# A change to a kernel

A Trainium2 kernel in Tile. Each change is traced through the code before it is run; then its result is given, and at the end why.

## The inputs

From the reference program:

~~~python
D_MODEL = 1024
BATCH = 1
SEQ = 2048
DEPTH = 1
DEC_BATCH = 8
DEC_SEQ = 8
PAST_LEN = 16384
PAGE_SIZE = 128
N_MIXERS = 4
NH = 4
GROUP_WIDTH = D_MODEL // N_MIXERS
HEAD_DIM = GROUP_WIDTH // NH
MIX_WIDTH = N_MIXERS * GROUP_WIDTH
D_FF = 4 * D_MODEL
EPS = 1e-6
RWKV_R_W = 32
RWKV_R_A = 32
RWKV_R_G = 64
RWKV_GN_EPS = 64e-5
GLA_R = 16
GLA_CHUNK = 16
GLA_GATE_NORM = 16.0
DN_CONV = 4
DN_CHUNK = 64
SSM_STATE = 128
SSM_GROUPS = 2
SSM_CONV = 4
SSM_CHUNK = 64
SSM_XBC = GROUP_WIDTH + 2 * SSM_GROUPS * SSM_STATE
RWKV_SIZES = (GROUP_WIDTH, GROUP_WIDTH, GROUP_WIDTH, RWKV_R_W, RWKV_R_A, RWKV_R_G)
GLA_SIZES = (GROUP_WIDTH, GROUP_WIDTH, GROUP_WIDTH, GROUP_WIDTH, GLA_R)
DN_SIZES = (3 * GROUP_WIDTH, GROUP_WIDTH, NH, NH)
SSM_SIZES = (GROUP_WIDTH, SSM_XBC, NH)
RWKV_COLS = sum(RWKV_SIZES)
GLA_COLS = sum(GLA_SIZES)
DN_COLS = sum(DN_SIZES)
SSM_COLS = sum(SSM_SIZES)
IN_SIZES = (RWKV_COLS, GLA_COLS, DN_COLS, SSM_COLS)
P_TOTAL = sum(IN_SIZES)
F32 = jnp.float32
~~~

The reference program's inputs, by name, type and shape:

~~~text
x_prompt: float32 [1, 2048, 1024]
x_sample: float32 [8, 8, 1024]
state_rwkv_shift: float32 [1, 8, 896]
state_rwkv_wkv: float32 [1, 8, 4, 64, 64]
state_gla: float32 [1, 8, 4, 64, 64]
state_dn_conv: float32 [1, 8, 3, 768]
state_dn: float32 [1, 8, 4, 64, 64]
state_ssm_conv: float32 [1, 8, 3, 768]
state_ssm: float32 [1, 8, 4, 64, 128]
c_prompt: float32 [1, 1024]
c_sample: float32 [8, 1024]
ada_w: float32 [1, 1024, 6144]
ada_b: float32 [1, 6144]
norm1_w: float32 [1, 1024]
norm2_w: float32 [1, 1024]
w_in: float32 [1, 1024, 3996]
w_out: float32 [1, 1024, 1024]
w_up: float32 [1, 1024, 4096]
w_down: float32 [1, 4096, 1024]
rwkv_mu: float32 [1, 896]
rwkv_w0: float32 [1, 256]
rwkv_w2: float32 [1, 32, 256]
rwkv_a0: float32 [1, 256]
rwkv_a2: float32 [1, 32, 256]
rwkv_g2: float32 [1, 64, 256]
rwkv_k_k: float32 [1, 256]
rwkv_k_a: float32 [1, 256]
rwkv_r_k: float32 [1, 256]
rwkv_ln_w: float32 [1, 256]
rwkv_ln_b: float32 [1, 256]
gla_gk_w2: float32 [1, 16, 256]
gla_gk_b: float32 [1, 256]
gla_norm_w: float32 [1, 256]
dn_conv_w: float32 [1, 4, 768]
dn_A_log: float32 [1, 4]
dn_dt_bias: float32 [1, 4]
dn_norm_w: float32 [1, 256]
ssm_conv_w: float32 [1, 4, 768]
ssm_conv_b: float32 [1, 768]
ssm_dt_bias: float32 [1, 4]
ssm_A_log: float32 [1, 4]
ssm_D: float32 [1, 4]
ssm_norm_w: float32 [1, 256]
final_norm_w: float32 [1024]
~~~

## The kernel

This version passes the check below. Parts that the changes do not touch are left out, as marked.

~~~python
import math
from contextlib import ExitStack
import numpy as np
import concourse.bass as bass
import concourse.tile as tile
from concourse import mybir
F32 = mybir.dt.float32
F32R = mybir.dt.float32r
U8 = mybir.dt.uint8
AF = mybir.ActivationFunctionType
ALU = mybir.AluOpType
AX = mybir.AxisListType
D = 1024
KT = 8
T_P = 2048
T_S = 64
NT = T_P + T_S
# ... lines 18 to 24 left out
WR, WH, WL = 4, 3, 3
A_SLOTS = [[("a0", "a1") if (i > 0) == (q > 0) else ("a2", "a3") for q in range(len(p))] for i, p in enumerate(A_PASSES)]
PCOLS = {"ada_b": 0, "norm1": 48, "norm2": 56, "final": 64}
NPP = 72
class Dense:
    def __init__(self, es, tc, io):
        self.tc, self.nc, self.io = tc, tc.nc, io
        nc = self.nc
        self.const = es.enter_context(tc.tile_pool(name="const", bufs=1))
        self.wp = es.enter_context(tc.tile_pool(name="wpool", bufs=1))
# ... lines 35 to 41 stand in the diff
        self.ident = c.tile([128, 128], F32, name="ident")
        nc.sync.dma_start(self.ident, io["c_ident"])
        self.ones = c.tile([128, 128], F32, name="ones")
        nc.vector.memset(self.ones, 1.0)
        self.pp = c.tile([128, NPP], F32, name="pp")
        nc.sync.dma_start(self.pp, io["pp"])
        self.biases = {}
        self.x2 = self.dram.tile([128, KT, NT], F32, name="x2d")
    def phase(self, pool, width, temps=4, xs=6, lo_eng=None):
        self.sb, self.W, self.temps, self.xs = pool, width, temps, xs
        self.lo_eng = lo_eng or [self.nc.vector]
    def n(self, p):
        self.uid += 1
        return f"{p}_{self.uid}"
    def bias(self, v):
        if v not in self.biases:
            t = self.const.tile([128, 1], F32, name=f"bias{len(self.biases)}")
# ... lines 59 to 64 left out
    def psum(self, tag="d"):
        if self.aux is None:
            return self.ps.tile([128, 512], F32, tag="d", name=self.n("psd"))
        pool, bufs = (self.ps, DPS) if tag == "d" else (self.aux, dict(t=AUX_T, e=5 - AUX_T)[tag])
        return pool.tile([128, 512], F32, tag=tag, name=self.n("ps" + tag), bufs=bufs)
    def d2(self, tag="d2", bufs=None):
        return self.sb.tile([128, self.W], F32, tag=tag, name=self.n(tag), bufs=bufs or self.temps)
    def act(self, tags, w, bufs=1):
        return [self.sb.tile([128, KT, w], F32R, tag=tag, name=self.n(tag), bufs=bufs) for tag in tags]
    def wload(self, src):
        nc, out = self.nc, []
        for h in range(2):
            raw = self.wp.tile([128, 512], F32, tag="wr", name=self.n("wr"), bufs=WR)
            hi = self.wp.tile([128, 512], F32R, tag="wh", name=self.n("wh"), bufs=WH)
            lo = self.wp.tile([128, 512], F32R, tag="wl", name=self.n("wl"), bufs=WL)
            self.w_dma = nc.sync.dma_start(raw, src[:, h * 512 : h * 512 + 512]).ins.name
            nc.scalar.copy(hi, raw)
            self.lo_i += 1
            self.lo_eng[self.lo_i % len(self.lo_eng)].tensor_tensor(out=lo, in0=raw, in1=hi.bitcast(F32), op=ALU.subtract)
            out.append((hi, lo))
        return out
    def after_w(self, dma):
        self.tc.add_manual_dep(dma.ins, self.w_dma, mybir.DependencyInfo(mybir.DependencyClass.NoSync, mybir.DependencyReason.SCHED_ONLY),
                               reason="weights first")
    def mm3(self, ps, w, ks, first=True, last=True, **kw):
        nc = self.nc
        whi, wlo = w
        for i, (xh, xl) in enumerate(ks):
# ... lines 93 to 96 left out
    def project(self, src, xs, tag="d"):
        w = self.wload(src)
        out = [self.psum(tag)[:, :n] for n, _, _ in xs]
        for h in range(2):
            for ps, (n, hi, lo) in zip(out, xs):
                self.mm3(ps, w[h], [(hi[:, k], lo[:, k]) for k in range(4 * h, 4 * h + 4)], h == 0, h == 1)
        return out
    def ada(self, raw, halves, psum, tmp):
        nc, c = self.nc, self.const
        self.ada_raw, self.ada_halves, self.ada_psum, self.ada_tiles = raw, halves, psum, []
        cT = tmp[:, 0:256].rearrange("p (k b) -> p k b", b=32)
# ... lines 108 to 110 left out
        sg = tmp[:, 256:328].rearrange("p (k b) -> p k b", b=9)
# ... lines 112 to 115 left out
        self.fold4 = tmp[:, 328:337]
# ... lines 117 to 119 left out
        self.mod = c.tile([128, 48, 9], F32, name="mod")
# ... lines 121 to 125 left out
    def ada_part(self, i):
        nc = self.nc
        g, k = (1, 0, 2, 3, 4, 5)[i // 8], i % 8
        raw = self.ada_raw()
        for h in range(2):
            d = nc.sync.dma_start(raw[h], self.io["ada_w"][g, k][:, h * 512 : h * 512 + 512])
            if self.w_dma:
                self.after_w(d)
        self.ada_tiles.append(raw)
# ... lines 135 to 137 left out
        ps = [self.ada_psum() for _ in range(2)]
        for k, w in enumerate(self.ada_tiles):
# ... lines 140 to 148 left out
        nc.vector.tensor_tensor(out=self.mod[:, g * 8 : g * 8 + 8], in0=pt[:, 0:72].rearrange("p (j b) -> p j b", b=9),
                                in1=self.P("ada_b", g * 8, 8).unsqueeze(2).to_broadcast([128, 8, 9]), op=ALU.add)
    def ada_fold(self, A, name, base):
        nc = self.nc
        nc.vector.tensor_scalar(out=A, in0=self.mod[:, base : base + 8, :], scalar1=1.0, scalar2=None, op0=ALU.add)
        w = self.P(name, 0, 8).unsqueeze(2).to_broadcast([128, 8, 9])
        nc.vector.tensor_tensor(out=A, in0=A, in1=w, op=ALU.mult)
    def rstd_bc(self, s, n):
# ... lines 157 to 165 left out
        for p, j0, j1 in ((bw, 0, full), (n % bw, full, nb)):
            if p and j1 > j0:
                nc.scalar.activation(c[:p, j0:j1], ps[:p, j0:j1], AF.Identity, scale=1.0 / D, bias=self.bias(EPS)[:p])
# ... lines 169 to 173 left out
        r = self.d2("rstd", 2)
        nc.scalar.copy(r[:, :n], ps[:, :n])
        return r
    def pow(self, ap, ex, p0=0):
        e = self.bias(ex)[p0 : p0 + ap.shape[0]]
        self.nc.gpsimd.tensor_tensor(out=ap, in0=ap, in1=e.to_broadcast(list(ap.shape)), op=ALU.pow)
# ... lines 180 to 185 left out
    def sumsq(self, s, x, first):
# ... lines 187 to 189 left out
        else:
            q = self.d2()[:, : x.shape[1]]
# ... lines 192 to 197 left out
    def modulate(self, src, r, A, shb, t0, n, hi, lo):
        nc = self.nc
        ns = self.split_cols(t0, n)
        for k in range(KT):
            x = self.xload(src, k, t0, n)
            t = self.d2()
            nc.vector.scalar_tensor_tensor(out=t[:, ns:n], in0=x[:, ns:n], scalar=A[:, k, 0:1], in1=r[:, ns:n],
                                           op0=ALU.mult, op1=ALU.mult)
            sh = self.mod[:, shb + k, 0:1]
            if self.mod_eng() is nc.gpsimd:
                nc.scalar.activation(t[:, ns:n], t[:, ns:n], AF.Identity, bias=sh)
                nc.scalar.copy(hi[:, k, ns:n], t[:, ns:n])
                nc.gpsimd.tensor_tensor(out=lo[:, k, ns:n], in0=t[:, ns:n], in1=hi[:, k, ns:n].bitcast(F32), op=ALU.subtract)
            else:
                nc.scalar.activation(hi[:, k, ns:n], t[:, ns:n], AF.Identity, bias=sh)
                nc.vector.scalar_tensor_tensor(out=lo[:, k, ns:n], in0=t[:, ns:n], scalar=sh,
                                               in1=hi[:, k, ns:n].bitcast(F32), op0=ALU.add, op1=ALU.subtract)
            if ns:
                xs = x[:, :ns]
                nc.vector.tensor_tensor(out=xs, in0=xs, in1=r[:, :ns], op=ALU.mult)
                nc.vector.tensor_tensor(out=self.b8(xs), in0=self.b8(xs), in1=self.m8(A[:, k, 1:9]), op=ALU.mult)
                nc.vector.tensor_tensor(out=self.b8(xs), in0=self.b8(xs), in1=self.m8(self.mod[:, shb + k, 1:9]), op=ALU.add)
                nc.scalar.copy(hi[:, k, :ns], xs)
                nc.vector.tensor_tensor(out=lo[:, k, :ns], in0=xs, in1=hi[:, k, :ns].bitcast(F32), op=ALU.subtract)
    def hold(self, tile):
        self.held = []
        for k in range(KT):
            self.held.append(tile(k))
            self.xget(self.held[k], self.io["xT"], k, *A_PASSES[0][0])
    def xget(self, t, src, k, t0, n):
        self.nc.sync.dma_start(t[:, :n], src[:, k, t0 : t0 + n])
    def xload(self, src, k, t0, n):
        if t0 == 0 and self.held is not None:
            return self.held[k]
        t = self.d2("xp", self.xs) if self.xalloc is None else self.xalloc()
        self.xget(t, src, k, t0, n)
        return t
    def stage_A(self, i, store, between):
        nc = self.nc
        acts = []
        for q, (t0, n) in enumerate(A_PASSES[i]):
# ... lines 239 to 243 left out
            self.held = None
        for j, ct in enumerate([31] + list(range(31))):
# ... lines 246 to 248 left out
            for (t0, n, _, _), ps in zip(acts, self.project(self.io["w_in"][ct], [(n, hi, lo) for _, n, hi, lo in acts])):
                o = self.d2("uo", 2)
                nc.scalar.copy(o[:, :n], ps)
                store(ct, t0, n, o)
    def norm_A(self, t0, n):
        s = self.d2("ssum", 2)
        for k in range(KT):
            self.sumsq(s[:, :n], self.xload(self.io["xT"], k, t0, n)[:, :n], k == 0)
        self.a_rstd[t0, n] = self.rstd_bc(s, n)
    def gated_add(self, dst, ps, base, ct, ns, n):
        nc = self.nc
        nc.vector.scalar_tensor_tensor(out=dst[:, ns:n], in0=ps[:, ns:n], scalar=self.mod[:, base + ct, 0:1], in1=dst[:, ns:n],
                                       op0=ALU.mult, op1=ALU.add)
        if ns:
# ... lines 263 to 279 stand in the diff
                    h = hi[:, q * 4 : q * 4 + 4, j : j + m]
                    nc.scalar.copy(h, p3)
                    nc.vector.tensor_tensor(out=lo[:, q * 4 : q * 4 + 4, j : j + m], in0=p3, in1=h.bitcast(F32), op=ALU.subtract)
            s = self.d2("ssum", 2) if salloc is None else salloc()
            for ct in range(KT):
                ps, = self.project(self.io["w_out"][ct], [(n, hi, lo)], "e")
                x = self.xload(self.io["xT"], ct, t0, n)
                self.gated_add(x, ps, 16, ct, self.split_cols(t0, n), n)
                nc.sync.dma_start(self.x2[:, ct, t0 : t0 + n], x[:, :n])
                self.sumsq(s[:, :n], x[:, :n], ct == 0)
            rs.append((s, n))
        return rs
    def F_mod(self, bi, rs, htags, hbufs=1):
        hs = []
        for (t0, n), r in zip(F_BLOCKS[bi], [self.rstd_bc(s[:, :n], n) for s, n in rs]):
            hi, lo = self.act(htags, n, hbufs)
            self.modulate(self.x2, r, self.A2, 24, t0, n, hi, lo)
            hs.append((n, hi, lo))
        return hs
    def split(self, hi, lo, x):
        nc = self.nc
# ... lines 301 to 342 stand in the diff
            hi = self.wp.tile([128, 512], F32R, tag="wh", name=self.n("wh"), bufs=WH)[:, :wide]
            lo = self.wp.tile([128, 512], F32R, tag="wl", name=self.n("wl"), bufs=WL)[:, :wide]
            self.split(hi, lo, x)
            return hi, lo
        yield parts(a11)
# ... lines 348 to 354 stand in the diff
        yield parts(s1)
        yield parts(a22)
        yield parts(s4)
    def quad(self, srcs, wide, blocks, read):
        ps = {}
        for i, w in enumerate(self.forms_w(srcs, wide)):
            bank, first = (0, 1, 0, 1, 2, 1, 2)[i], i in (0, 1, 4)
            for b, n, xs in blocks:
                if first:
                    ps[b, bank] = self.psum("de"[b])[:, :n]
                p = ps[b, bank]
                hi, lo = xs[i]
                self.mm3(p, w, [(hi[:, k], lo[:, k]) for k in range(wide // 128)], first, True, skip_group_check=True)
                read(b, i, p)
    def up_quad(self, pair, blocks, tmp, out):
        nc = self.nc
        held = {}
        def read(b, i, p):
            n = p.shape[1]
            t = lambda tag: tmp(b, tag)[:, :n]
            if i == 0:
                s = held[b, "s"] = t("s")
                nc.scalar.copy(s, p)
                return
            if i in (1, 3):
                u = held[b, i] = t("u" if i == 1 else "v")
                nc.vector.tensor_tensor(out=u, in0=p, in1=held[b, "s"], op=ALU.add)
                return
            r = t("r")
            if i == 2:
                nc.scalar.activation(r, p, AF.Relu)
            else:
                nc.vector.tensor_tensor(out=r, in0=p, in1=held[b, {4: 3, 5: "s", 6: 1}[i]], op=ALU.add)
                nc.scalar.activation(r, r, AF.Relu)
            nc.scalar.activation(r, r, AF.Square)
            row, col = {2: (0, 0), 4: (1, 1), 5: (1, 0), 6: (0, 1)}[i]
            out(2 * pair + row, 2 * b + col, r)
        self.quad([self.io["w_up"][2 * pair + i] for i in range(2)], 512, blocks, read)
    def F_up(self, bi, hs, ftile, cc):
        nc = self.nc
        tiles = F_BLOCKS[bi]
        b0 = tiles[0][0]
        f = []
        for j in range(4):
            fh, fl = ftile(j)
            for (t0, n), ps in zip(tiles, self.project(self.io["w_up"][cc * 4 + j], hs)):
                o = t0 - b0
                r = self.d2()
# ... lines 403 to 405 left out
                nc.vector.tensor_tensor(out=fl[:, o : o + n], in0=r[:, :n], in1=fh[:, o : o + n].bitcast(F32), op=ALU.subtract)
            f.append((fh, fl))
        return f
    def hidden(self, f_d, cc, take, raws, parts):
        f = []
        for j in range(4):
            raw = take(raws)
            self.nc.sync.dma_start(raw.bitcast(F32), f_d[cc * 4 + j])
            hi, lo = take(parts), take(parts)
            self.split(hi, lo, raw.bitcast(F32))
            f.append((hi, lo))
        return f
    def F_down2(self, tiles, f, acc, cc):
        for c2 in range(4):
            w = self.wload(self.io["w_down"][cc, c2])
            for ci in range(2):
                ct = c2 * 2 + ci
                for i, (o, n) in enumerate(tiles):
# ... lines 424 to 426 left out
    def F_end2(self, acc, t0, o, n):
        nc = self.nc
        s = self.d2("ssum", 2)
# ... lines 430 to 441 left out
    def F_down(self, bi, f, acc, cc, one=None):
        tiles = F_BLOCKS[bi]
        b0 = tiles[0][0]
        for c2 in range(4):
            w = self.wload(self.io["w_down"][cc, c2])
            for ci in range(2):
                ct = c2 * 2 + ci
                for t0, n in tiles if one is None else [one]:
# ... lines 450 to 453 left out
    def F_acc(self, bi, acc):
        tiles = F_BLOCKS[bi]
        b0, n_all = tiles[0][0], sum(n for _, n in tiles)
        self.nc.sync.dma_start(acc, self.x2[:, :, b0 : b0 + n_all])
    def F_end(self, bi, acc, one=None):
        nc = self.nc
        tiles = F_BLOCKS[bi]
        b0 = tiles[0][0]
        for t0, n in tiles if one is None else [one]:
            o = t0 - b0
            s = self.d2("ssum", 2)
# ... lines 465 to 478 left out
S = 256
# ... lines 480 to 485 left out
BUFS = {"t1": 7, "u1": 2, "t2": 5, "u2": 2, "m1": 3, "m2": 2}
# ... lines 487 to 497 left out
    def tile(self, shape, dt, tag, name, bufs=1):
        tag = self.tag(tag)
        return self.pool.tile(shape, dt, tag=tag, name=name, bufs=BUFS.get(tag, bufs))
class Mix:
    def __init__(self, K, es, pcols, const):
        self.K, self.tc, self.nc, self.io = K, K.tc, K.nc, K.io
        nc = self.nc
        self.pc = pcols
        self.sb = Slots(es.enter_context(self.tc.tile_pool(name="mix", bufs=1)))
        self.ps = es.enter_context(self.tc.tile_pool(name="mps", bufs=1, space=bass.MemoryType.PSUM))
        self.const = c = const
# ... lines 509 to 516 left out
    def n(self, p):
        return self.K.n(p)
# ... lines 519 to 525 left out
        return self.sb.tile([128, w], F32, tag=tag, name=self.n(tag), bufs=bufs)
    def f2(self, tag):
        return self.sb.tile([128, 512], F32, tag=tag, name=self.n(tag), bufs=1)
# ... lines 529 to 531 left out
        return self.sb.tile([128, 1024], F32, tag=tag, name=self.n(nm or tag), bufs=1)
    def v3(self, ap, b):
        return ap.rearrange("p (a b) -> p a b", b=b)
    def solve(self, NB, tag, blk=32, merge=True):
# ... lines 536 to 542 left out
        tmp = self.sb.tile([128, 8, 32], F32, tag="Xt", name=self.n("Xt"), bufs=1)
        nc.vector.tensor_copy(X, self.v3(self.x0, 32))
        for j in range(31, 0, -1):
# ... lines 546 to 550 left out
            nc.vector.tensor_tensor(out=tmp[:, :n, :w], in0=X[:, a:hi, j : j + 1].to_broadcast([128, n, w]),
                                    in1=MM[:, j, lo:j].unsqueeze(1).to_broadcast([128, n, w]), op=ALU.mult)
            nc.vector.tensor_tensor(out=X[:, a:hi, lo:j], in0=X[:, a:hi, lo:j], in1=tmp[:, :n, :w], op=ALU.add)
# ... lines 554 to 580 left out
    def init(self):
        nc, c = self.nc, self.const
        for t, src in ((self.mp, self.io["mp"]), (self.mk, self.io["c_masks"]), (self.lw, self.io["lw"]), (self.nb, self.io["nb"][:, 0:2]),
                       (self.x0, self.io["c_x0"])):
            nc.sync.dma_start(t, src)
# ... lines 586 to 614 left out
    def log1p_of(self, eng, p, e):
        eng.tensor_scalar(out=p, in0=e, scalar1=LOG1P[-1], scalar2=None, op0=ALU.mult)
        for co in LOG1P[-2::-1]:
            eng.scalar_tensor_tensor(out=p, in0=p, scalar=co, in1=e, op0=ALU.add, op1=ALU.mult)
    def log1p_wide(self, p, e):
# ... lines 620 to 622 left out
        add = lambda o, a, b: nc.gpsimd.tensor_tensor(out=o, in0=a, in1=b, op=ALU.add)
        e2, c = t(), t()
        pair = lambda o, i: nc.scalar.activation(o, e, AF.Identity, scale=LOG1P[i + 1], bias=self.K.bias(LOG1P[i]))
# ... lines 626 to 641 left out
    def gates(self, od):
# ... lines 643 to 670 left out
        for tt in range(2):
# ... lines 672 to 675 left out
            pl = self.psum()
            nc.tensor.matmul(pl, lhsT=self.m_seg, rhs=r.rearrange("p k h i -> p (k h i)"), start=True, stop=True)
            Lt = L[:, tt].rearrange("p k x -> p (k x)")
            nc.scalar.activation(Lt, pl, AF.Exp)
# ... lines 680 to 700 left out
    def conv_silu(self, uload, ct, hi, wb, bias, t0, outs):
# ... lines 702 to 710 left out
        for q in range(2):
            w = lambda i: self.cw[:, wb + q * 4 + i : wb + q * 4 + i + 1]
            if bias is None:
                nc.scalar.activation(y[:, q], uv[:, q, 3:], AF.Copy, scale=w(3))
            else:
                nc.scalar.activation(y[:, q], uv[:, q, 3:], AF.Identity, scale=w(3), bias=self.cw[:, bias + q : bias + q + 1])
# ... lines 717 to 737 left out
    def gdn(self, uload, yout, t0, od=None, gt=None):
# ... lines 739 to 753 left out
        for i, src in enumerate((qT, kT)):
            sq = self.t()[:, :512].rearrange("p (a b) -> p a b", b=256)
            nc.scalar.activation(sq, src, AF.Square)
# ... lines 757 to 772 left out
        for src, dst, sc in ((kT, kN, gt["el"][:, 0].rearrange("p t h -> p (t h)")), (vT, vN, invs)):
            ps = self.psum()
            for tt in range(2):
                for pr in range(2):
                    x = tt * 256 + pr * 128
                    nc.tensor.transpose(ps[:, x : x + 128], src[:, pr, tt * 128 : tt * 128 + 128], self.K.ident)
# ... lines 779 to 783 left out
        for p, (qo, ko) in enumerate(((0, 64), (192, 128))):
# ... lines 785 to 789 left out
        for hh in range(2):
            hr = 64 * hh
            ps = self.psum()
            for tt in range(2):
                for pr in range(2):
                    x = (tt * 2 + pr) * 128
                    for j, src in enumerate((kT, qT)):
                        for p in range(2):
# ... lines 798 to 800 left out
                            nc.tensor.matmul(ps[b : b + 64, x + j * 64 : x + j * 64 + 64], lhsT=kT[hr : hr + 64, pr, ck : ck + 64],
                                             rhs=src[hr : hr + 64, pr, cq : cq + 64], start=True, stop=True)
            pv = ps.rearrange("p (t r j x) -> p t r j x", t=2, r=2, j=2)
            Lv = L[:, :, 0].rearrange("p t (r h x) -> p t r h x", r=2, h=2)[:, :, :, hh]
            qs = slice(hh * 4, hh * 4 + 4)
# ... lines 806 to 813 left out
        for c in range(4):
# ... lines 815 to 820 left out
            nc.vector.tensor_tensor(out=R[b : b + 64], in0=vN[b : b + 64, tt], in1=ru[b : b + 64, 0:256], op=ALU.subtract)
# ... lines 822 to 847 left out
    def head_norm(self, yN, R, nt, d, sc, eps, eps_ap, wi, z):
# ... lines 849 to 856 left out
        if eps_ap is None:
# ... lines 858 to 863 left out
        if z is not None:
            nc.gpsimd.tensor_tensor(out=yN, in0=yN, in1=z, op=ALU.mult)
    def ssd(self, uload, yout, t0, od=None, gt=None):
# ... lines 867 to 911 left out
        py = self.psum()
# ... lines 913 to 942 left out
    def gla(self, uload, yout, t0, od=None, gt=None):
# ... lines 944 to 949 left out
        for pr in range(2):
# ... lines 951 to 1091 left out
        nc.vector.tensor_scalar(out=h[:, 2:4], in0=P("a0", 0, 2), scalar1=0.5, scalar2=None, op0=ALU.mult)
# ... lines 1093 to 1096 left out
        for pr in range(2):
# ... lines 1098 to 1125 left out
    def rwkv_lora(self, L, n):
# ... lines 1127 to 1131 left out
        for j, o in ((0, 0), (1, 32)):
            ps = self.psum()
            th = self.t()
            for pr in range(2):
                nc.tensor.matmul(ps[:, pr * n : pr * n + n], lhsT=self.lw[o : o + 32, pr * 128 : pr * 128 + 128], rhs=L[o : o + 32, :n],
                                 start=True, stop=True)
                nc.scalar.activation(th[:, pr * n : pr * n + n], ps[:, pr * n : pr * n + n], AF.Tanh, scale=0.5,
                                     bias=self.r_h[:, 2 * j + pr : 2 * j + pr + 1])
            out.append(th)
        return out
    def rwkv(self, uload, yout, t0, od=None, gt=None):
# ... lines 1143 to 1150 left out
        nc.scalar.activation(lw, lw, AF.Identity, scale=e05, bias=self.K.bias(e05))
# ... lines 1152 to 1177 left out
        for pr in range(2):
# ... lines 1179 to 1210 left out
        def second(tl):
# ... lines 1212 to 1231 left out
        for pr in range(2):
# ... lines 1233 to 1262 left out
        self.gn_fold(128, 2, [(slice(0, 64), VP[0:64, :, 0]), (slice(64, 128), VP[64:128, :, 1])], bonus, gN, gc)
# ... lines 1264 to 1310 left out
    def group_norm(self, yN, R, nt, gN, c, src=None, sq=None):
# ... lines 1312 to 1315 left out
        y0 = y4 if src is None else self.v3(src, 64)
        sq = (self.t() if sq is None else sq)[0:R, : nt * 256].rearrange("p (a b) -> p a b", b=64)
# ... lines 1318 to 1321 left out
        nc.vector.tensor_tensor(out=y4, in0=y0, in1=b8(st[:, 0:g]), op=ALU.subtract)
# ... lines 1323 to 1329 left out
    def sample_init(self):
        nc, c = self.nc, self.const
# ... lines 1332 to 1341 left out
    def s_inter(self, st, act, slots):
# ... lines 1343 to 1345 left out
        for pr in range(2):
            for b in range(8):
                for hh in range(2):
                    hs = slice(64 * hh, 64 * hh + 64)
# ... lines 1350 to 1354 left out
    def s_expand(self, src, rows):
        nr = rows.stop - rows.start
        x = self.t()[:, :512].rearrange("p (a b) -> p a b", b=64)
        self.nc.gpsimd.tensor_tensor(out=x[rows], in0=src.unsqueeze(1).to_broadcast([nr, 8, 64]),
# ... lines 1359 to 1362 left out
    def rwkv_s(self, uload):
# ... lines 1364 to 1399 left out
        for pr in range(2):
            nc.tensor.transpose(ps[0:64, pr * 128 : pr * 128 + 128], v[:, pr], self.K.ident)
        nc.scalar.copy(VP[0:64], ps[0:64, 0:256])
        t2 = lambda: self.t()[:, :128].rearrange("p (a b) -> p a b", b=n)
        kh, sq, k2, rk = t2(), t2(), t2(), t2()
        thv = self.v3(tha[:, :128], n)
        for pr in range(2):
# ... lines 1407 to 1413 left out
        for pr in range(2):
# ... lines 1415 to 1428 left out
        for pr in range(2):
# ... lines 1430 to 1440 left out
        for hh in range(2):
            hs = slice(64 * hh, 64 * hh + 64)
# ... lines 1443 to 1446 left out
            qs = slice(hh * 2, hh * 2 + 2)
# ... lines 1448 to 1453 left out
        for pr in range(2):
# ... lines 1455 to 1461 left out
        for pr in range(2):
# ... lines 1463 to 1477 left out
        for pr in range(2):
            py = self.psum()
            for hh in range(2):
                hd = pr * 2 + hh
                vx = self.s_expand(VP[:, hd * 64 : hd * 64 + 64], slice(0, 128))
# ... lines 1483 to 1488 left out
        self.gn_fold(64, 1, [(slice(0, 64), VP[0:64].unsqueeze(1))], ns[0:64, 0:4], gN[0:64, 0:1], gc)
        self.group_norm(yN, 64, 1, gN[0:64, 0:1], gc)
        self.s_yout(yN, 0)
    def gates_s(self, od):
# ... lines 1493 to 1515 left out
        pl = self.psum()
        nc.tensor.matmul(pl, lhsT=self.m8_seg, rhs=r.rearrange("p k i -> p (k i)"), start=True, stop=True)
        Lf = L.rearrange("p k x -> p (k x)")
        nc.scalar.activation(Lf, pl, AF.Exp)
# ... lines 1520 to 1534 left out
        for pr in range(2):
# ... lines 1536 to 1540 left out
    def conv_silu_s(self, uload, ct, hi, wb, bias, init):
# ... lines 1542 to 1545 left out
        for q in range(2):
# ... lines 1547 to 1550 left out
            if bias is None:
                nc.scalar.activation(yq, uv[:, q, :, 3:], AF.Copy, scale=w(3))
            else:
                nc.scalar.activation(yq, uv[:, q, :, 3:], AF.Identity, scale=w(3), bias=self.cw[:, bias + q : bias + q + 1])
# ... lines 1555 to 1570 left out
    def gdn_s(self, uload, gt):
# ... lines 1572 to 1586 left out
        s1, s2 = self.v3(sq[:, 0:128], 64), self.v3(sq[:, 128:384], 128)
        nc.scalar.activation(s1, qT, AF.Square)
        nc.scalar.activation(s2, kT, AF.Square)
        for pr in range(2):
            nc.tensor.matmul(sm[0:64, pr * 2 : pr * 2 + 2], lhsT=s1[:, pr], rhs=self.hm, start=True, stop=True)
            nc.tensor.matmul(sm[:, 4 + pr * 2 : 6 + pr * 2], lhsT=s2[:, pr], rhs=self.hm, start=True, stop=True)
# ... lines 1593 to 1603 left out
        for src, dst, sc in ((kT, kN, gt["el"][:, 0]), (vT, vN, invs)):
            ps = self.psum()
            for pr in range(2):
                nc.tensor.transpose(ps[:, pr * 128 : pr * 128 + 128], src[:, pr], self.K.ident)
# ... lines 1608 to 1615 left out
        for hh in range(2):
            hs = slice(64 * hh, 64 * hh + 64)
            ps = self.psum()
            for pr in range(2):
                for j, src in enumerate((kT[hs, pr, 0:64], qT[hs, pr])):
                    x = pr * 128 + j * 64
                    nc.tensor.matmul(ps[64:128, x : x + 64], lhsT=kT[hs, pr, 0:64], rhs=src, start=True, stop=True)
            pv = ps[64:128, 0:256].rearrange("p (r j x) -> p r j x", r=2, j=2)
            Lv = gt["L"][64:128, 0].rearrange("p (r h x) -> p r h x", r=2, h=2)[:, :, hh]
            qs = slice(hh * 2, hh * 2 + 2)
# ... lines 1626 to 1634 left out
        for pr in range(2):
# ... lines 1636 to 1638 left out
        nc.vector.tensor_tensor(out=R[64:128], in0=vN[64:128], in1=ru[64:128, 0:256], op=ALU.subtract)
# ... lines 1640 to 1651 left out
        self.s_update(S0, lambda hd: kN[64:128, hd * 64 : hd * 64 + 64], lambda hd: w[64:128, hd * 64 : hd * 64 + 64], slice(64, 128),
# ... lines 1653 to 1658 left out
        for pr in range(2):
# ... lines 1660 to 1668 left out
    def ssd_s(self, uload, gt):
# ... lines 1670 to 1678 left out
        R = slice(0, 64)
# ... lines 1680 to 1682 left out
        for pr in range(2):
            nc.tensor.transpose(ps[R, pr * 128 : pr * 128 + 128], xT[:, pr], self.K.ident)
            nc.tensor.transpose(ps[R, 256 + pr * 128 : 384 + pr * 128], BT[:, pr], self.K.ident)
        t1, t2 = self.t(), self.t()
        xD, xdt, xde, BN = t1[R, 0:256], t1[R, 256:512], t2[R, 0:256], t2[R, 256:512]
# ... lines 1688 to 1698 left out
        for i, tag in enumerate(("KQ", "MM")):
# ... lines 1700 to 1709 left out
        py = self.psum()
# ... lines 1711 to 1720 left out
        for i, Z0 in enumerate(Zh):
            zv = Z0.rearrange("p b h d -> p (b h) d")
            nc.gpsimd.tensor_tensor(out=zv, in0=zv, in1=el[:, 16 * i : 16 * i + 16].unsqueeze(2).to_broadcast([128, 16, 64]), op=ALU.mult)
        for hd in range(4):
# ... lines 1725 to 1727 left out
            for i, Z0 in enumerate(Zh):
                nc.vector.tensor_tensor(out=Z0[:, :, hd], in0=Z0[:, :, hd], in1=self.v3(ps[:, 256 * i : 256 * i + 256], 64), op=ALU.add)
        for i, Z0 in enumerate(Zh):
# ... lines 1731 to 1735 left out
    def gla_s(self, uload, od):
# ... lines 1737 to 1742 left out
        for pr in range(2):
            pz = ps[:, pr * 64 : pr * 64 + 64]
            nc.tensor.matmul(pz, lhsT=self.gw[:, pr * 128 : pr * 128 + 128], rhs=od[0:16, 0:64], start=True, stop=True)
            nc.scalar.activation(az[:, pr], pz, AF.Abs, bias=self.P("gk_b", pr))
# ... lines 1747 to 1749 left out
        nc.vector.tensor_tensor(out=zm, in0=zm, in1=l, op=ALU.subtract)
        b8 = v2()
        self.cumsum(fl(b8), fl(zm), 8)
        q, k, v = (self.t("u", 3)[:, :128].rearrange("p (a b) -> p a b", b=64) for _ in range(3))
        for i, x in enumerate((q, k, v)):
            for j in range(2):
                uload(x[:, j].rearrange("p (b x) -> p b x", x=8), TG + 2 * i + j)
        R = slice(0, 64)
        ps = self.psum()
        for pr in range(2):
# ... lines 1760 to 1762 left out
        l8 = self.K.bias(-math.log(8.0))
        q1, k1, k7, E = v2(), v2(), v2(), v2()
        i16 = 1.0 / 16
        nc.scalar.activation(E, b8, AF.Exp, scale=i16, bias=l8)
# ... lines 1767 to 1773 left out
        nc.vector.tensor_tensor(out=g8(E), in0=last.to_broadcast([128, 16, 8]), in1=g8(b8), op=ALU.subtract)
# ... lines 1775 to 1780 left out
        for hh in range(2):
            hs = slice(64 * hh, 64 * hh + 64)
# ... lines 1783 to 1787 left out
        for pr in range(2):
# ... lines 1789 to 1794 left out
        for pr in range(2):
# ... lines 1796 to 1806 left out
        self.s_yout(yN, 1)
MC = [("mu", 7), ("w0", 2), ("a0", 2), ("k_k", 2), ("k_a", 2), ("r_k", 2), ("gk_b", 2), ("dn_cw", 24), ("ssm_cw", 24), ("ssm_cb", 6)]
def mcols():
    o, d = 0, {}
    for n, w in MC:
        d[n] = o
        o += w
    d["_n"] = o
    return d
# ... lines 1816 to 1824 stand in the diff
class Lanes:
    def __init__(self, tc):
        self.tc, self.cur = tc, None
        self.at = {"1": 0, "2": 0, "dense": 1000000}
    def level(self):
        self.at["1"] = self.at["2"] = max(self.at["1"], self.at["2"])
    def use(self, lane):
        if self.cur:
            self.at[self.cur] = self.tc.cur_priority
        self.cur = lane
        self.tc.cur_priority = self.at[lane]
def build(tc, io):
    nc = tc.nc
    with ExitStack() as es:
        lo = [nc.gpsimd, nc.vector]
        lanes = Lanes(tc)
        lanes.use("dense")
        K = Dense(es, tc, io)
        tiles = [tn for p in A_PASSES for tn in p]
        u_d = [[K.dram.tile([128, n], F32, name=f"u{ct}_{i}") for i, (_, n) in enumerate(tiles)] for ct in range(32)]
        y_d = [K.dram.tile([S if b < 8 else T_S, D], F32, name=f"yd{b}") for b in range(9)]
        def store(ct, t0, n, o):
            i = [t for t, _ in tiles].index(t0)
# ... lines 1848 to 1852 left out
        def pieces(t0, n):
            for i, (a, w) in enumerate(tiles):
                lo, hi = max(t0, a), min(t0 + n, a + w)
                if lo < hi:
                    yield i, lo - a, lo - t0, hi - lo
        def uload(dst, ct, t0, n, rows=128):
            for i, a, o, w in pieces(T_S + t0, n):
                nc.sync.dma_start(dst[:, o : o + w], u_d[ct][i][0:rows, a : a + w])
        def uload_s(dst, ct):
            (i, a, _, w), = pieces(0, T_S)
            nc.sync.dma_start(dst, u_d[ct][i][:, a : a + w].rearrange("p (b x) -> p b x", x=8))
# ... lines 1864 to 1875 stand in the diff
        K.phase(p1s, AW, 3, 3, lo)
        M = Mix(K, pm, mcols(), p1s)
        tags = [("r", t) for t in ("AR", "KB", "KBn", "VP", "G2")] + [("d", t) for t in ("L", "KQ", "MM")]
        turn, more = [0], []
        def ada_halves():
            M.sb.who("r")
            return [M.t(w=520)[:, 0:512] for _ in range(2)]
        def ada_raw():
            i = turn[0]
            turn[0] += 1
            if 8 <= i < 14:
                if not more:
                    a = p1s.tile([128, 2, 1024], F32, tag="a3 a0 a1".split()[(i - 8) // 2], name=K.n("ada"), bufs=1)
                    more.extend([a[:, 1], a[:, 0]])
                raw = more.pop()
            else:
                who, tag = tags[i % len(tags)]
                M.sb.who(who)
                raw = M.p4(tag, "ada")
            return [raw[:, 0:512], raw[:, 512:1024]]
# ... lines 1896 to 1904 left out
        def sample():
            M.sb.who("d")
            od = M.sb.tile([48, 256], F32, tag="od", name="od_s", bufs=1)
            (j, a, _, w), = pieces(0, T_S)
# ... lines 1909 to 1915 left out
        M.yout_s = lambda m, yN: nc.sync.dma_start(y_d[8][:, m * 256 : m * 256 + 256], yN[0:T_S, 0])
        done, first = 0, {}
        for i in range(len(A_PASSES)):
            def between(j):
                if i == 0:
                    K.ada_part(16 + j)
                if i == len(A_PASSES) - 1 and j == OUT_AT:
                    first["rs"] = K.F_out(0, yload, ("a0", "a1"))
                if i == len(A_PASSES) - 1 and j == MOD_AT:
                    first["hs"] = K.F_mod(0, first["rs"], ("a0", "a1"))
# ... lines 1926 to 1930 left out
            end = sum(n for p in A_PASSES[: i + 1] for _, n in p) - T_S
# ... lines 1932 to 1950 left out
        pl = es.enter_context(tc.tile_pool(name="left", bufs=1, side="left", reuse_waits="tile"))
        hs = first["hs"]
        for bi in range(SMALL):
            final = bi == SMALL - 1
            n = F_BLOCKS[bi][0][1]
            acc = p1s.tile([128, KT, n], F32, tag="a2", name=K.n("acc"), bufs=1)
            f0 = p1s.tile([128, 2, 4, n], F32R, tag="a3", name=K.n("f"), bufs=1)
            K.F_acc(bi, acc)
            for cc in range(8):
                f = K.F_up(bi, hs, lambda j: (f0[:, 0, j], f0[:, 1, j]), cc)
                if cc == 7:
                    rs = K.F_out(bi + 1, yload, ("a0", "a1"))
                    if final:
                        rs2 = K.F_out(bi + 2, yload, ("a0", "a1"), slice(0, 1), salloc=lambda: pl.tile([128, BIG], F32, tag="ssum", name=K.n("ssum"), bufs=2))
                K.F_down(bi, f, acc, cc)
            if not final:
                hs = K.F_mod(bi + 1, rs, ("a0", "a1"))
                K.F_end(bi, acc)
        K.aux = es.enter_context(tc.tile_pool(name="aux", bufs=1, space=bass.MemoryType.PSUM))
        K.phase(pl, BIG, D2_BUFS, None, lo)
        K.xalloc = K.d2
        two = (SMALL, SMALL + 1)
        W2 = 4 * BIG
        slots = {}
        def slot(pool, tag):
            slots[tag] = pool.tile([128, W2], F32R, tag=tag, name=K.n("sl"), bufs=1)
            return slots[tag]
# ... lines 1978 to 1984 stand in the diff
        p1.__exit__(None, None, None)
        pr = es.enter_context(tc.tile_pool(name="right", bufs=1, side="right", reuse_waits="tile"))
        K.phase(pl, BIG, D2_BUFS, None, lo)
# ... lines 1988 to 2002 stand in the diff
        acc = []
        for ct, tag in enumerate(["x12", "x13"] + [f"z{i}" for i in range(6)]):
            t = slot(pl if tag[0] == "x" else pr, tag).bitcast(F32)
            nc.sync.dma_start(t, K.x2[:, ct, T0:])
            acc.append(t)
        turn = {id(raws): 0, id(free): 0}
        def take(tags):
            tag = tags[turn[id(tags)] % len(tags)]
            turn[id(tags)] += 1
            return slot(pl if tag[0] == "x" else pr, tag)
        tiles4 = [(i * BIG, BIG) for i in range(4)]
# ... lines 2014 to 2023 left out
class HalfTiles:
    def __init__(self, halves):
        self.halves = halves
    def __getitem__(self, key):
        p, k = key[0], key[1]
        if isinstance(k, int):
            return self.halves[k // 4][(p, k % 4) + tuple(key[2:])]
        return self.halves[k.start // 4][(p, slice(k.start % 4, k.start % 4 + k.stop - k.start)) + tuple(key[2:])]
# ... lines 2032 to 2091 left out
def _results(r):
# ... lines 2093 to 2106 left out
    return tuple(np.ascontiguousarray(a) for a in out)
# ... lines 2108 to 2119 left out
~~~

## The check

Each version is built for the chip and then run in the instruction-level simulator with its race detector on. The run must end, and the outputs must be finite and agree with the reference within bounds. A version can fail by a data race, a semaphore race, a deadlock, NaN or inf, wrong values, a read of memory that it has not written, or a refusal by the build. The simulator fills memory that was never written with NaN and refuses most reads of bytes that still belong to an earlier tile. Tile gives a tile its slot at its first write; tiles of one tag take their slots in the order in which the code first writes them, while other ready work may be reordered; a deadlock over slots is found when the kernel is built.

## Change 1, to the kernel above

~~~diff
--- before.py
+++ after.py
@@ -35,7 +35,7 @@
         self.ps = es.enter_context(tc.tile_pool(name="dps", bufs=DPS, space=bass.MemoryType.PSUM))
         self.dram = es.enter_context(tc.tile_pool(name="dram", bufs=1, space=bass.MemoryType.DRAM))
         self.uid = self.lo_i = self.mod_i = 0
-        self.held = self.aux = self.w_dma = self.xalloc = None
+        self.held = self.aux = self.w_dma = self.xalloc = self.dsh = None
         self.a_rstd = {}
         nc.scalar.preload_act_table_set("exp_and_others")
         c = self.const
@@ -263,17 +263,20 @@
             q = self.d2()[:, :ns]
             nc.vector.tensor_tensor(out=self.b8(q), in0=self.b8(ps[:, :ns]), in1=self.m8(self.mod[:, base + ct, 1:9]), op=ALU.mult)
             nc.vector.tensor_tensor(out=dst[:, :ns], in0=dst[:, :ns], in1=q, op=ALU.add)
-    def F_out(self, bi, yload, ytags, which=slice(None), act=None, salloc=None):
+    def F_out(self, bi, yload, ytags, which=slice(None), act=None, salloc=None, yall=None):
         nc = self.nc
         rs = []
         for t0, n in F_BLOCKS[bi][which]:
             hi, lo = (act or self.act)(ytags, n)
             for j in range(0, n, 128):
                 m = min(128, n - j)
+                ya = yall and yall(t0 + j, m)
                 for q in range(2):
                     ps = self.psum("t")
                     for k in range(4):
-                        if k % 2 == 0:
+                        if ya is not None:
+                            yc = ya[:, q * 512 + k // 2 * 256 :]
+                        elif k % 2 == 0:
                             yc = yload(t0 + j, m, q * 2 + k // 2)
                         nc.tensor.transpose(ps[:, k * m : k * m + m], yc[:m, k % 2 * 128 : k % 2 * 128 + 128], self.ident[:m, :m])
                     p3 = ps[:, : 4 * m].rearrange("p (k m) -> p k m", m=m)
@@ -301,42 +304,57 @@
         nc.scalar.copy(hi, x)
         self.lo_i += 1
         self.lo_eng[self.lo_i % len(self.lo_eng)].tensor_tensor(out=lo, in0=x, in1=hi.bitcast(F32), op=ALU.subtract)
-    def forms_x(self, bi, rs, slot):
+    def forms_x(self, bi, rs, slot, out, tmp):
         nc = self.nc
         (ta, n), (tb, _) = F_BLOCKS[bi]
+        if self.dsh is None:
+            self.dsh = self.const.tile([128, 4], F32, name="dsh")
+            nc.vector.tensor_tensor(out=self.dsh, in0=self.mod[:, 28:32, 0], in1=self.mod[:, 24:28, 0], op=ALU.subtract)
         ra, rb = [self.rstd_bc(s[:, :n], n) for s, n in rs]
-        out = [tuple(slot(2 * i + j).bitcast(F32R).rearrange("p (k n) -> p k n", k=4) for j in range(2)) for i in range(7)]
+        out += [tuple(slot(2 * i + j).rearrange("p (k n) -> p k n", k=4) for j in range(2)) for i in range(7)]
         for k in range(4):
             q = {}
-            for name, kk, t0, r in (("11", k, ta, ra), ("12", k, tb, rb), ("22", k + 4, tb, rb), ("21", k + 4, ta, ra)):
-                x = self.xload(self.x2, kk, t0, n)
-                t = x[:, :n]
+            for name, kk, t0, r in (("12", k, tb, rb), ("11", k, ta, ra), ("22", k + 4, tb, rb), ("21", k + 4, ta, ra)):
+                t = q[name] = tmp(k, False)[:, :n]
+                self.xget(t, self.x2, kk, t0, n)
                 nc.vector.scalar_tensor_tensor(out=t, in0=t, scalar=self.A2[:, kk, 0:1], in1=r[:, :n], op0=ALU.mult, op1=ALU.mult)
-                nc.scalar.activation(t, t, AF.Identity, bias=self.mod[:, 24 + kk, 0:1])
-                q[name] = t
-            sub = lambda a, b, eng: (lambda o: (eng.tensor_tensor(out=o, in0=a, in1=b, op=ALU.subtract), o)[1])(self.d2()[:, :n])
-            put = lambda i, x: self.split(out[i][0][:, k], out[i][1][:, k], x)
-            put(0, q["11"])
-            t1 = sub(q["12"], q["11"], nc.vector)
-            t2 = sub(q["22"], t1, nc.vector)
-            put(1, t2)
-            put(2, q["21"])
-            put(3, sub(q["22"], q["12"], nc.gpsimd))
+            def sub(a, b, eng, o=None):
+                o = tmp(k, True)[:, :n] if o is None else o
+                eng.tensor_tensor(out=o, in0=a, in1=b, op=ALU.subtract)
+                return o
+            def put(i, x, sh=None):
+                hi, lo = out[i][0][:, k], out[i][1][:, k]
+                if sh is None:
+                    self.split(hi, lo, x)
+                else:
+                    nc.scalar.activation(hi, x, AF.Identity, bias=sh)
+                    nc.vector.scalar_tensor_tensor(out=lo, in0=x, scalar=sh, in1=hi.bitcast(F32), op0=ALU.add, op1=ALU.subtract)
+            s0, s1, ds = self.mod[:, 24 + k, 0:1], self.mod[:, 28 + k, 0:1], self.dsh[:, k : k + 1]
+            t1 = sub(q["12"], q["11"], nc.gpsimd)
+            put(0, q["11"], s0)
+            put(2, q["21"], s1)
+            yield
+            u = sub(q["22"], t1, nc.vector)
+            v = sub(q["22"], q["12"], nc.gpsimd, q["12"])
+            put(1, u, s1)
+            w = sub(q["21"], u, nc.gpsimd, q["21"])
             put(4, t1)
-            put(5, sub(q["21"], t2, nc.gpsimd))
-            put(6, q["22"])
-        return out
+            yield
+            put(6, q["22"], s1)
+            put(3, v, ds)
+            put(5, w)
+            yield
     def forms_w(self, srcs, wide):
         nc = self.nc
+        ws = lambda: self.sb.tile([128, 512], F32, tag="ws", name=self.n("ws"), bufs=4)[:, :wide]
         raw = {}
-        for h in range(2):
-            for i, src in enumerate(srcs):
-                t = self.wp.tile([128, 512], F32, tag="wr", name=self.n("wr"), bufs=WR)
-                nc.sync.dma_start(t[:, :wide], src[:, h * wide : h * wide + wide])
-                raw[i, h] = t[:, :wide]
+        for i, h in ((0, 0), (1, 0), (1, 1), (0, 1)):
+            t = ws() if (i, h) == (1, 0) else self.wp.tile([128, 512], F32, tag="wr", name=self.n("wr"), bufs=WR)[:, :wide]
+            nc.sync.dma_start(t, srcs[i][:, h * wide : h * wide + wide])
+            raw[i, h] = t
         a11, a12, a21, a22 = raw[0, 0], raw[0, 1], raw[1, 0], raw[1, 1]
-        def comb(a, b, op):
-            o = self.sb.tile([128, 512], F32, tag="ws", name=self.n("ws"), bufs=4)[:, :wide]
+        def comb(a, b, op, out=None):
+            o = ws() if out is None else out
             nc.gpsimd.tensor_tensor(out=o, in0=a, in1=b, op=op)
             return o
         def parts(x):
@@ -348,7 +366,7 @@
         s1 = comb(a21, a22, ALU.add)
         s2 = comb(s1, a11, ALU.subtract)
         yield parts(s2)
-        s3 = comb(a11, a21, ALU.subtract)
+        s3 = comb(a11, a21, ALU.subtract, a21)
         s4 = comb(a12, s2, ALU.subtract)
         yield parts(a12)
         yield parts(s3)
@@ -1816,9 +1834,8 @@
 SAMPLE = 0
 OUT_AT = 10
 MOD_AT = 26
-D2_BUFS = 9
-OUT_P = 1
-MOD_P = 5
+D2_BUFS = 6
+SOLO = 12
 SMALL = sum(len(b) == 1 for b in F_BLOCKS)
 NB = max(map(len, F_BLOCKS))
 BIG = max(n for b in F_BLOCKS[SMALL:] for _, n in b)
@@ -1864,12 +1881,14 @@
         def yout(m, t0, yN):
             nc.sync.dma_start(y_d[t0 // S][:, m * 256 : m * 256 + 256].rearrange("(t p) c -> p t c", p=128), yN)
         def yload(t0, m, q):
-            t = (K.d2("xp", K.xs) if K.xalloc is None else K.xalloc())[:, :256]
+            t = K.d2("xp", K.xs)[:, :256]
+            yget(t, t0, m, slice(q * 256, q * 256 + 256))
+            return t
+        def yget(t, t0, m, cols):
             for b, a0, a1 in [(8, 0, T_S)] + [(b, T_S + b * S, T_S + b * S + S) for b in range(8)]:
                 lo, hi = max(t0, a0), min(t0 + m, a1)
                 if lo < hi:
-                    nc.sync.dma_start(t[lo - t0 : hi - t0], y_d[b][lo - a0 : hi - a0, q * 256 : q * 256 + 256])
-            return t
+                    nc.sync.dma_start(t[lo - t0 : hi - t0], y_d[b][lo - a0 : hi - a0, cols])
         p1 = tc.tile_pool(name="phase1", bufs=1, side="right")
         pm = ExitStack()
         p1s = p1.__enter__()
@@ -1978,7 +1997,16 @@
         def y_act(tags, n):
             t = [slot(pr, tag).rearrange("p (k n) -> p k n", k=4) for tag in tags]
             return [HalfTiles(t[:2]), HalfTiles(t[2:])]
-        x2 = K.forms_x(two[0], rs, lambda i: slot(pl, f"x{i}"))
+        def yall(t0, m):
+            t = slot(pr, yslots.pop(0)).bitcast(F32)[:, :1024]
+            yget(t, t0, m, slice(0, 1024))
+            return t
+        yslots = ["z6", "z7", "z8"]
+        x2, x3 = [], []
+        small = lambda tag, bufs: pl.tile([128, BIG], F32, tag=tag, name=K.n(tag), bufs=bufs)
+        first_x = lambda k, second: (small("s2", 3) if second else pl.tile([128, 512], F32, tag="ws", name=K.n("xw"), bufs=4)) if k % 2 else K.d2()
+        for _ in K.forms_x(two[0], rs, lambda i: slot(pl, f"x{i}"), x2, first_x):
+            pass
         K.phase(p1s, AW, 3, 3, lo)
         K.xalloc = None
         K.F_end(SMALL - 1, acc)
@@ -1988,15 +2016,21 @@
         f_d = [K.dram.tile([128, W2], F32, name=f"fd{i}") for i in range(32)]
         T0 = F_BLOCKS[two[0]][0][0]
         K.xalloc = lambda: pr.tile([128, BIG], F32, tag="r2", name=K.n("r2"), bufs=3)
-        tmp = lambda b, tag: K.xalloc() if tag == "r" else K.d2()
+        tmp = lambda b, tag: K.xalloc() if tag == "r" else K.d2() if b else small("s2", 3)
         fout = lambda ct, q, r: nc.sync.dma_start(f_d[ct][:, q * BIG : q * BIG + BIG], r)
-        for p in range(16):
-            if p == OUT_P:
-                rs2 += K.F_out(two[1], yload, [f"z{i}" for i in range(4)], slice(1, 2), act=y_act)
-            if p == MOD_P:
-                x3 = K.forms_x(two[1], rs2, lambda i: slot(pr, f"z{i}"))
+        late = list(range(16 - SOLO, 16))
+        for i, p in enumerate(late):
             K.up_quad(p, [(0, BIG, x2)], tmp, fout)
-        for p in range(16):
+            if i == 0:
+                rs2 += K.F_out(two[1], yload, ["z0", "z2", "z3", "z4"], slice(1, 2), act=y_act, yall=yall)
+                mod = K.forms_x(two[1], rs2, lambda i: slot(pr, f"z{i}"), x3, lambda k, second: K.d2())
+            else:
+                next(mod)
+        for _ in mod:
+            pass
+        for p in range(16 - SOLO):
+            K.up_quad(p, [(0, BIG, x2), (1, BIG, x3)], tmp, fout)
+        for p in late:
             K.up_quad(p, [(1, BIG, x3)], tmp, fout)
         raws = [f"x{i}" for i in range(4)]
         free = [f"x{i}" for i in range(4, 12)] + [f"z{i}" for i in range(6, 14)]
~~~

### Trace

1. Hunks in the diff's order.
 - `__init__`: adds `self.dsh = None`.
 - `F_out`: optional `yall`. One tile `ya` per 128 rows feeds the transposes instead of one `yload` tile per quarter.
 - `forms_x`: now a generator with three yields per `k`. It fills `out`, takes temporaries from `tmp`, moves the shift from `x` into `put`, adds the const tile `dsh` [128,4], and computes v and w in place.
 - `forms_w`: a21 moves from tag `wr` to tag `ws`, the load order changes, and s3 overwrites a21.
 - Constants: `D2_BUFS` 9 to 6; `SOLO = 12` replaces `OUT_P` and `MOD_P`.
 - `yload`: split into `yload` and `yget`; the `xalloc` branch goes.
 - `yall` uses tags z6 to z8. `x2` and `x3` now start as empty lists that `forms_x` fills. `first_x` uses `d2`, `ws` and the new tag `s2` (3 buffers).
 - The up loop becomes 12 solo pairs on block 0, 4 joint pairs, then 12 pairs on block 1.

2. `F_out` indices. `yc = ya[:, q * 512 + k // 2 * 256 :]`, then `yc[:m, k % 2 * 128 : ...+128]`. For q=0, k=0 this is columns 0 to 127; for q=0, k=3 it is 256+128=384; for q=1, k=3 it is 512+256+128=896, ending at 1024. These are the columns the old quarter loads gave. Only `:m` rows are read, and `yget` writes rows `lo - t0 : hi - t0` for every y block that meets the range, so the rows come out complete. With `yall` None, `ya` is None and the old path runs.

3. Does `yslots` run out? It holds three names and one is popped per 128 columns of `n = BIG`. The `F_BLOCKS` line is left out. `tiles4 = [(i * BIG, BIG) for i in range(4)]` and `K.x2[:, ct, T0:]` into a 4*BIG tile give 4*BIG = 2112 - T0. Three pops require BIG at most 384, and the 1024-column view requires BIG at least 256. At BIG = 384 the 28 x and z slots alone take 28*6144 = 172032 B, beside about 20480 B of weight tiles, 8192 B of `ws`, 13824 B of `d2` and `s2`, and 10752 B of `ssum`, `rstd` and `r2`. That sums to 225280 B against about 212992 B. The passing kernel has the same total, so BIG is below 384 and the pops suffice. The lower bound cannot be proved from the printed lines; 2112/6 = 352 fits the structure.

4. z slots. `F_out` uses z0, z2, z3, z4 for y hi and lo, and z6 to z8 for raw y. `forms_x` then takes z0 to z13 at its first `next`. Could an x3 write land on live y data? Each is a new tile of a one-buffer tag, first written later in code, so it waits for the transposes and projections that read the old one. Those readers need nothing from x3. `HalfTiles(t[:2])` and `t[2:]` still pair hi and lo by four k each.

5. `yload` without `xalloc`. After `K.phase(pl, BIG, D2_BUFS, None, lo)` it would ask for `d2("xp", None)`. The only `F_out` there passes `yall`, so `yload` is not called; the earlier calls run in the p1s phase with three xp buffers.

6. `forms_x` algebra. Shifts: 11 and 12 carry s0 (`mod[24+k]`); 21 and 22 carry s1 (`mod[28+k]`). t1 = 12-11 has no shift. u = 22-t1 carries s1, and `put(1, u, s1)` adds it. v = 22-12 carries s1-s0, and `dsh` is `mod[28:32] - mod[24:28]`, matching `put(3, v, ds)`. w = 21-u has none. Forms 0, 2 and 6 get s0, s1, s1. All seven agree with the removed code. `dsh` is written on VectorE before its first use as a bias; lazily made const tiles already exist through `bias`.

7. In-place writes. v goes into q12 after t1, the last other reader of q12. w goes into q21 after `put(2, q21, s1)` has both its reads in code. These are recorded write-after-read dependencies, so ScalarE, VectorE and GpSimd are ordered by semaphores. GpSimd operands are all SBUF; the Trainium skill bars GpSimd from PSUM. VectorE's two-input operands start at partition 0, so the different-quadrant rule for two SBUF inputs is not touched.

8. Temporaries. For x3, each k takes four loads plus t1 and u: six `d2`, exactly `D2_BUFS`. Can k stall on itself? v and w reuse tiles, so no seventh is asked for. The solo up pairs use `s2` for s, u, v and `r2` for r, so they take no `d2` between yields. For x2, even k takes six `d2`; odd k takes four `ws` and two `s2`, within 4 and 3. For x2, k+2 waits only on readers of k, which need nothing of k+2; for x3, k+1 waits only on readers of k, which need nothing of k+1.

9. Generator trips. There are 4*3 = 12 yields. At i=0 the generator is created only; i=1 to 11 gives 11 `next` calls, the first filling `x3` through `out +=`, which mutates the caller's list. The last call reaches k=3's second yield. `for _ in mod` then runs `put(6)`, `put(3)`, `put(5)` for k=3. No `StopIteration` arises, and x3 is complete before the joint pairs. The two `rstd` tiles stay held throughout; no other `rstd` request in `pl` stands in the printed late loop.

10. `forms_w`. Per quad `ws` gets a21, s1, s2, s4: four, its buffer count. `wr` gets a11, a22, a12: three of four. `s3 = comb(a11, a21, SUB, a21)` destroys a21 after s1 read it; hunk and context show no later use of a21 itself. The order a11, s2, a12, s3, s1, a22, s4 is unchanged. Could the next quad's a21 take a slot before s4? Same-tag tiles are first written in code order, so s4 comes first.

11. Up coverage. `late` is 4 to 15. Block 0 gets 4 to 15 then 0 to 3; block 1 gets 0 to 3 then 4 to 15. Every `f_d` row and column is written once. In joint pairs block 0 uses tag d and block 1 tag e. Each takes three bank tiles per pair, as each did when run alone. Block 0 holds three `s2` tiles, block 1 three of six `d2`; `held` is keyed by b. s frees at i=5, v at 4, u at 6, so the next pair proceeds.

12. `F_out` at i=0 takes x from `r2`, emptied by earlier code, and project banks from e, which no earlier code has used, and `ssum` in `pl` holds its second tile. x3 loads read `self.x2` after its stores as a tracked DRAM tile.

13. Space. `pl` loses three `d2` of BIG and gains three `s2` of BIG: net zero. `const` gains `dsh`, 32 B padded. `ws` was already in `pl` but is now first used while p1 is open; if pools grow only as used, 8192 B join that earlier peak. p1s contents are partly left out, so that total cannot be formed; the later peak gains only 32 B.

14. Weighing. No printed line breaks a value, an order or a slot count. The riskiest access is the x3 temporary set at exactly six `d2`; it closes by `tmp = lambda b, tag: ... K.d2() if b else small("s2", 3)`, which keeps solo pairs off that tag. The remainder is a possible refusal for space. The forecast is a pass.

Verdict before the run: it passes the check (chance of passing: 79 in 100).

### Result

The version passed the check.

## Why change 1 passed

A near version read memory that it had not written, or went out of bounds:

~~~text
RuntimeError: Attempt to read data for sbuf tensor sl_5211_28266 (id: 4157) accessed memory that's potentially conflicting with
  - a1_4869_26675 (line 73, 
~~~

From that version to this one:

~~~diff
--- before.py
+++ after.py
@@ -2025,6 +2025,8 @@
                 rs2 += K.F_out(two[1], yload, ["z0", "z2", "z3", "z4"], slice(1, 2), act=y_act, yall=yall)
                 mod = K.forms_x(two[1], rs2, lambda i: slot(pr, f"z{i}"), x3, lambda k, second: K.d2())
-            if i > 0:
-                next(mod, None)
+            else:
+                next(mod)
+        for _ in mod:
+            pass
         for p in range(16 - SOLO):
             K.up_quad(p, [(0, BIG, x2), (1, BIG, x3)], tmp, fout)
~~~

The riskiest place is the count of generator steps. `forms_x` yields three times for each of four `k`, so it has 12 segments. With `SOLO = 12`, the loop over `late` creates `mod` at `i == 0` and calls `next(mod)` for `i` = 1 to 11, which is 11 steps. The eleventh stops at the second yield of `k` = 3. Still unrun are `put(6, q["22"], s1)`, `put(3, v, ds)` and `put(5, w)` for that `k`. `for _ in mod: pass` runs them before the joint pairs read `x3`.

The near version also advanced 11 times and had no drain. The last quarter of forms 6, 3 and 5, in slots z12, z13, z6, z7, z10 and z11, was therefore never written. The message shows a read of a slot tile, `sl_5211_28266`, meeting bytes of `a1_4869_26675`, a phase-one tile. The message does not give the form: form 3 is likely, because `quad` reaches it first among the three.

The deciding rule comes from the code and the message: every quarter of a slot tile must be written before `mm3` reads it, since the simulator refuses bytes that still belong to an earlier tile.

On a chip. No chip run of this version is shown, and a pass in the simulator leaves that open.

The trace in hindsight. Step 9 decided it: 12 yields, 11 `next` calls, and the drain running the last three puts of `k` = 3. That is the fault the near version shows. 

The pass settles the doubts left open in step 3 (three pops, 1024 columns fitting) and step 13 (the earlier peak with `ws`), for the simulator and build only. Step 3 leaned on the left-out `F_BLOCKS` line and a likely width of 352; step 13 on unseen p1s contents.

To carry over. When a producer is turned into a generator advanced from another loop, count its yields against the `next` calls, and check that the code after the final yield reached is run before the first reader of its output.
